# A change to a kernel

A Trainium2 kernel in Tile for eight cores. Each change is traced through the code before it is run; then its result is given, and at the end why.

## The inputs

From the reference program:

~~~python
D_MODEL = 1024
BATCH = 1
SEQ = 1024
DEPTH = 1
MEM_LEN = 256
RMS_EPS = 1e-5
SSM_HEADS = 8
SSM_HEAD_DIM = 64
SSM_WIDTH = SSM_HEADS * SSM_HEAD_DIM
SSM_STATE = 128
SSM_GROUPS = 2
CONV_WIDTH = 4
CHUNK = 128
CONV_CH = SSM_WIDTH + 2 * SSM_GROUPS * SSM_STATE
ATTN_HEADS = 8
KV_HEADS = 2
Q_PER_KV = ATTN_HEADS // KV_HEADS
HEAD_DIM = 64
ATTN_WIDTH = ATTN_HEADS * HEAD_DIM
KV_WIDTH = KV_HEADS * HEAD_DIM
WINDOW = 128
BLOCK = WINDOW
QKV_COLS = ATTN_WIDTH + 2 * KV_WIDTH
MIX_WIDTH = SSM_WIDTH + ATTN_WIDTH
IN_COLS = SSM_WIDTH + CONV_CH + SSM_HEADS + QKV_COLS
REL_BUCKETS = 32
REL_MAX_DIST = 128
CROSS_HEADS = 4
CROSS_HEAD_DIM = 128
CROSS_WIDTH = CROSS_HEADS * CROSS_HEAD_DIM
N_EXPERTS = 32
TOP_K = 4
D_FF = D_MODEL
SWIGLU_ALPHA = 1.702
SWIGLU_LIMIT = 7.0
MOE_BLOCK = 128
kernel_name = "hybrid_ssd_swa_sink_t5_memxattn_moe"
_drawn_inputs = setup_float32
def setup_float32(seed: int = 0) -> dict:
    key = jax.random.key(0)
    ks = iter(jax.random.split(key, 40))
    L = DEPTH
    f32 = jnp.float32
    def nrm(shape, scale):
        return jax.random.normal(next(ks), shape, f32) * scale
    def gain(shape):
        return 1.0 + nrm(shape, 0.05)
    dt0 = jnp.exp(jax.random.uniform(next(ks), (L, SSM_HEADS), f32)
                  * (math.log(0.1) - math.log(0.001)) + math.log(0.001))
    dt_bias = dt0 + jnp.log(-jnp.expm1(-dt0))
    a_log = jnp.log(jax.random.uniform(next(ks), (L, SSM_HEADS), f32, minval=1.0, maxval=16.0))
    return {
        "x": nrm((BATCH, SEQ, D_MODEL), 1.0),
        "mem": nrm((BATCH, MEM_LEN, D_MODEL), 1.0),
        "g_mix": gain((L, D_MODEL)),
        "w_in": nrm((L, D_MODEL, IN_COLS), D_MODEL ** -0.5),
        "b_qkv": nrm((L, QKV_COLS), 0.02),
        "conv_w": nrm((L, CONV_WIDTH, CONV_CH), CONV_WIDTH ** -0.5),
        "conv_b": nrm((L, CONV_CH), 0.02),
        "dt_bias": dt_bias,
        "a_log": a_log,
        "d_skip": gain((L, SSM_HEADS)),
        "g_ssm_out": gain((L, SSM_WIDTH)),
        "attn_sinks": nrm((L, ATTN_HEADS), 0.5),
        "rel_bias": nrm((REL_BUCKETS, ATTN_HEADS), 0.5),
        "w_out": nrm((L, MIX_WIDTH, D_MODEL), MIX_WIDTH ** -0.5),
        "b_out": nrm((L, D_MODEL), 0.02),
        "g_cross": gain((L, D_MODEL)),
        "g_mem": gain((L, D_MODEL)),
        "w_q_cross": nrm((L, D_MODEL, CROSS_WIDTH), D_MODEL ** -0.5),
        "w_kv_cross": nrm((L, D_MODEL, 2 * CROSS_WIDTH), D_MODEL ** -0.5),
        "w_o_cross": nrm((L, CROSS_WIDTH, D_MODEL), CROSS_WIDTH ** -0.5),
        "g_ffn": gain((L, D_MODEL)),
        "w_router": nrm((L, D_MODEL, N_EXPERTS), D_MODEL ** -0.5),
        "b_router": nrm((L, N_EXPERTS), 0.01),
        "w1": nrm((L, N_EXPERTS, D_MODEL, 2 * D_FF), D_MODEL ** -0.5),
        "b1": nrm((L, N_EXPERTS, 2 * D_FF), 0.01),
        "w2": nrm((L, N_EXPERTS, D_FF, D_MODEL), D_FF ** -0.5),
        "b2": nrm((L, N_EXPERTS, D_MODEL), 0.01),
        "g_final": gain((D_MODEL,)),
    }
def setup_float32(seed=0):
    import zlib
    import numpy as np
    out = dict(_drawn_inputs(seed))
    spreads = {}
    factors = {'attn_sinks': 7.283, 'g_cross': 3.336, 'b1': 8.0, 'b2': 8.0}
    for name, (base, spread) in spreads.items():
        noise = np.random.default_rng([zlib.crc32(name.encode()), seed]).standard_normal(out[name].shape)
        drawn = base * np.exp(spread * noise) if base else spread * noise
        out[name] = jnp.asarray(drawn.astype(out[name].dtype))
    for name, factor in factors.items():
        out[name] = (out[name] * factor).astype(out[name].dtype)
    return out
def setup_inputs():
    return {k: jnp.asarray(v).astype(jnp.bfloat16) for k, v in setup_float32(0).items()}
~~~

## The kernel

This version passes the check below. Parts that the changes do not touch are left out, as marked.

~~~python
import math
import numpy as np
import ml_dtypes
import concourse.bass as bass
from concourse import mybir
F32 = mybir.dt.float32
BF = mybir.dt.bfloat16
H = mybir.dt.float16
I32 = mybir.dt.int32
U32 = mybir.dt.uint32
AF = mybir.ActivationFunctionType
OP = mybir.AluOpType
AX = mybir.AxisListType
ET = mybir.EngineType
P = 128
NEG = -1.0e30
CAP = 256
GROUPS = [list(range(8))]
ALL = ("core_a", "core_b", "hbm")
def input_shard_spec():
    return {
        "w_kv_cross": (None, None, ALL),
        "w1": (None, ALL, None, None),
        "b1": (None, ALL, None),
        "w2": (None, ALL, None, None),
        "b2": (None, ALL, None),
    }
def _t5_bucket(d):
    d = np.maximum(d, 0)
    ratio = np.maximum(d, 16).astype(np.float32) / np.float32(16)
    large = 16 + (np.log(ratio) / np.float32(math.log(8.0)) * np.float32(16)).astype(np.int32)
    return np.where(d < 16, d, np.minimum(large, 31))
def _tables():
    bf = ml_dtypes.bfloat16
    i = np.arange(P)
    ident = np.eye(P, dtype=np.float32)
    tri_le = (i[:, None] <= i[None, :]).astype(np.float32)
    tri_lt = (i[:, None] < i[None, :]).astype(np.float32)
    iota = np.broadcast_to(np.arange(CAP, dtype=np.float32), (P, CAP))
    tok = np.zeros((P, 8, 3), np.float32)
    tok[:, :, 0] = i[:, None]
    tok[:, :, 1] = 128 * np.arange(8)[None, :]
    tok[:, :, 2] = 1
    cb = np.concatenate([ident, tri_le, tri_lt, np.ones((P, P)), iota, tok.reshape(P, 24), ident[::-1], NEG * (1 - tri_le)], axis=1).astype(bf)
    slot = i[:, None] + 128.0 * np.arange(8)[None, :]
    cf = np.concatenate([ident, tri_le, np.ones((P, P)), slot], axis=1).astype(np.float32)
    j = np.arange(384)
    dist = 255 - j
    ok = (dist >= 0) & (dist < 128)
    oh = np.zeros((33, 384), np.float32)
    b = _t5_bucket(dist)
    for c in range(384):
        if ok[c]:
            oh[b[c], c] = 1
        else:
            oh[32, c] = NEG
    pt = np.zeros((8, 76), np.float32)
    for c in range(8):
        pt[c, 0] = float(c > 0)
        pt[c, 1] = 0.0 if c > 0 else NEG
        m = np.zeros((8, 8), np.float32)
        for cp in range(8):
            for jj in range(8):
                m[cp, jj] = float(cp < jj < c)
        pt[c, 2:66] = m.reshape(-1)
        pt[c, 66:74] = (np.arange(8) < c)
    return cb, cf, oh.astype(bf), pt
def kernel(tc, ins, outs):
    nc = tc.nc
    V, S, G, T = nc.vector, nc.scalar, nc.gpsimd, nc.tensor
    out = outs[0]
    cb_np, cf_np, oh_np, pt_np = _tables()
    cb_d = nc.inline_tensor(cb_np, name="cb_const")
    ch_d = nc.inline_tensor(np.eye(P, dtype=np.float16), name="ch_const")
    cf_d = nc.inline_tensor(cf_np, name="cf_const")
    oh_d = nc.inline_tensor(oh_np, name="oh_const")
    pt_d = nc.inline_tensor(pt_np, name="pid_const")
    toep_d = nc.dram_tensor("toep", [8, 384], BF)
    u3_all = nc.dram_tensor("u3_all", [1024, 1024], BF)
    part_d = nc.dram_tensor("moe_part", [1024 + 2 * P, 1024], BF)
    from contextlib import ExitStack
    es = ExitStack()
    cst = es.enter_context(tc.tile_pool(name="cst", bufs=1))
    ew = es.enter_context(tc.tile_pool(name="ew", bufs=1))
    ps = es.enter_context(tc.psum_pool(name="ps", bufs=1))
    s1 = ExitStack()
    p1 = s1.enter_context(tc.tile_pool(name="p1", bufs=1))
    sA = ExitStack()
    pA = sA.enter_context(tc.tile_pool(name="pA", bufs=1))
    def ps_tile(shape, dt, tag, bufs):
        return ps.tile(shape, dt, tag=tag, bufs=bufs, name=f"ps_{tag}")
    def tp(shape, dt=BF):
        return ps_tile(shape, dt, "tp", 2)
    def mm(shape=(P, 512), dt=F32):
        return ps_tile(list(shape), dt, "mm", 4)
    def sm(shape, dt=F32):
        return ps_tile(list(shape), dt, "sm", 2)
    def after(dma, ins_):
        tc.add_manual_dep(dma.ins, ins_.ins.name, mybir.DependencyInfo(mybir.DependencyClass.Sync, mybir.DependencyReason.DATA), reason="load order")
    pid_sp = nc.sync.partition_id()
    x2d = ins["x"].rearrange("b s d -> (b s) d")
    xx = pA.tile([P, 2, 1024], BF, name="xx", tag="xx")
    x_prev, x_own = xx[:, 0, :], xx[:, 1, :]
    nc.sync.dma_start(out=x_own, in_=x2d[bass.ds(pid_sp * 128, 128), :])
    prev_row = nc.sync.snap((pid_sp + 7) % 8 * 128)
    nc.sync.dma_start(out=x_prev, in_=x2d[bass.ds(prev_row, 128), :])
    cb = cst.tile([P, cb_np.shape[1]], BF, name="cb")
    nc.scalar.dma_start(out=cb[:], in_=cb_d[:, :])
    rows = pA.tile([40, P], BF, name="rows")
    rowl = pA.tile([24, P], BF, name="rowl")
    def ld(q, r, k, n=8, t=None):
        q.dma_start(out=(rows if t is None else t)[r:r + n, :], in_=ins[k].rearrange("l (k p) -> (l k) p" if n == 8 else "l j (k p) -> (l j k) p", p=P))
    ld(nc.scalar, 0, "g_mix")
    cf = cst.tile([P, cf_np.shape[1]], F32, name="cf")
    nc.scalar.dma_start(out=cf[:], in_=cf_d[:, :])
    ld(nc.scalar, 8, "conv_w", 32)
    identh = cst.tile([P, P], H, name="identh")
    nc.scalar.dma_start(out=identh[:], in_=ch_d[:, :])
    convb = p1.tile([8, P], BF, name="convb")
    nc.scalar.dma_start(out=convb[:], in_=ins["conv_b"].rearrange("l (k p) -> (l k) p", p=P))
    bc8 = p1.tile([P, 4, 8], BF, name="bc8")
    def ld8(q, i, k):
        q.dma_start(out=bc8[:, i, :], in_=ins[k][0:1, :].to_broadcast([P, 8]))
    ld8(nc.scalar, 0, "dt_bias")
    ld8(nc.scalar, 1, "a_log")
    pt = cst.tile([P, 76], F32, name="pt")
    nc.sync.dma_start(out=pt[:], in_=pt_d[bass.ds(pid_sp, 1), :].to_broadcast([P, 76]))
    identb, trib_le, trib_lt, onesb = (cb[:, k * P:(k + 1) * P] for k in range(4))
    iota = cb[:, 512:512 + CAP]
    tokc = cb[:, 512 + CAP:512 + CAP + 24].rearrange("p (r c) -> p r c", c=3)
    flip = cb[:, 536 + CAP:664 + CAP]
    negm = cb[:, 664 + CAP:792 + CAP]
    identf, trif_le, onesf = (cf[:, k * P:(k + 1) * P] for k in range(3))
    slotf = cf[:, 384:392]
    prevflag, negflag = pt[:, 0:1], pt[:, 1:2]
    m1 = pt[:, 2:66].rearrange("p (c j) -> p c j", c=8)
    valid = pt[:, 66:74]
    w_in = pA.tile([P, 8, 2312], BF, name="w_in")
    wi = ins["w_in"].rearrange("l (k p) c -> p (l k) c", p=P)
    SP = nc.sync
    SP.dma_start(out=w_in[:, :, 1024:1544], in_=wi[:, :, 1024:1544])
    for r, k in ((0, "g_mem"), (8, "g_ffn"), (16, "g_cross")):
        ld(SP, r, k, t=rowl)
    SP.dma_start(out=w_in[:, :, 512:1024], in_=wi[:, :, 512:1024])
    mem = pA.tile([P, 2, 1024], BF, name="mem")
    SP.dma_start(out=mem[:], in_=ins["mem"].rearrange("b (t p) d -> p (b t) d", p=P))
    w_kv = pA.tile([P, 8, 128], BF, name="w_kv")
    SP.dma_start(out=w_kv[:], in_=ins["w_kv_cross"].rearrange("l (k p) c -> p (l k) c", p=P))
    reltab = pA.tile([33, 8], BF, name="reltab")
    V.memset(reltab[:], 1.0)
    SP.dma_start(out=reltab[0:32, :], in_=ins["rel_bias"][:, :])
    oh = pA.tile([33, 384], BF, name="oh")
    SP.dma_start(out=oh[:], in_=oh_d[:, :])
    SP.dma_start(out=w_in[:, :, 1544:2312], in_=wi[:, :, 1544:2312])
    row1 = p1.tile([1, 768], BF, name="row1")
    SP.dma_start(out=row1[:], in_=ins["b_qkv"][:, :])
    b_out = p1.tile([8, P], BF, name="b_out")
    SP.dma_start(out=b_out[:], in_=ins["b_out"].rearrange("l (k p) -> (l k) p", p=P))
    b_q, b_k, b_v = row1[:, 0:512], row1[:, 512:640], row1[:, 640:768]
    ld8(SP, 2, "d_skip")
    ld8(SP, 3, "attn_sinks")
    SP.dma_start(out=w_in[:, :, 0:512], in_=wi[:, :, 0:512])
    w_out = p1.tile([P, 8, 1024], BF, name="w_out")
    g_ssm = p1.tile([P, 512], BF, name="g_ssm")
    SP.dma_start(out=g_ssm[:], in_=ins["g_ssm_out"][0:1, :].to_broadcast([P, 512]))
    rows2 = pA.tile([32, P], BF, name="rows2")
    SP.dma_start(out=rows2[:], in_=ins["b2"].rearrange("l e (k p) -> (l e k) p", p=P))
    b1rows = pA.tile([32, 256], BF, name="b1rows")
    SP.dma_start(out=b1rows[:], in_=ins["b1"].rearrange("l e (k c) -> (l e k) c", c=256))
    SP.dma_start(out=w_out[:], in_=ins["w_out"].rearrange("l (k p) c -> p (l k) c", p=P))
    def load_w1(e, pool=None, bufs=2):
        t = (pool or ew).tile([P, 8, 2048], BF, tag="w1", bufs=bufs, name="w1t")
        v = ins["w1"][0, e].rearrange("(k p) c -> p k c", p=P)
        return t, [nc.sync.dma_start(out=t[:, k:k + 2, :], in_=v[:, k:k + 2, :]) for k in (0, 2, 4, 6)]
    def load_w2(e, pool=None, bufs=1, t=None):
        if t is None:
            t = (pool or ew).tile([P, 8, 1024], BF, tag="w2", bufs=bufs, name="w2t")
        v = ins["w2"][0, e].rearrange("(k p) c -> p k c", p=P)
        return t, [nc.sync.dma_start(out=t[:, k:k + 4, :], in_=v[:, k:k + 4, :]) for k in (0, 4)]
    mhalf = cst.tile([P, 1], F32, name="mhalf")
    V.memset(mhalf[:], -0.5)
    junk = cst.tile([P, 512], BF, name="junk")
    def rstd_of(ss, n, name, eps=1e-5):
        w = ss.shape[1]
        a = cst.tile([P, w], F32, name=name + "_ms")
        V.tensor_scalar(a[:], ss, 1.0 / n, eps, OP.mult, OP.add)
        r = cst.tile([P, w], F32, name=name + "_rstd")
        G.tensor_tensor(r[:], a[:], mhalf[:].to_broadcast([P, w]), OP.pow)
        return r
    def sumsq(src, name, w=1, cols=1024):
        ss = cst.tile([P, w], F32, name=name + "_ss")
        for i in range(w):
            S.activation(junk[:, :cols], src[:, i * cols:(i + 1) * cols], AF.Square, accum_out=ss[:, i:i + 1])
        return ss
    uT = pA.tile([P, 8, 256], H, name="uT")
    xn = pA.tile([P, 2, 1024], H, name="xn", tag="xn")
    dump = xn[:].bitcast(BF)
    ssx = cst.tile([P, 2], F32, name="x_ss")
    S.activation(dump[:, 1, :], x_own, AF.Square, accum_out=ssx[:, 1:2])
    V.scalar_tensor_tensor(dump[:, 0, :], x_prev, 1.0, x_prev, OP.mult, OP.mult, accum_out=ssx[:, 0:1])
    rx = rstd_of(ssx[:], 1024, "x")
    rx0 = cst.tile([P, 1], F32, name="rx0")
    V.tensor_tensor(rx0[:], rx[:, 0:1], prevflag, OP.mult)
    def vecs(t, n, name):
        v = cst.tile([P, n], F32, name=name)
        p = tp([P, n])
        T.transpose(p[:], t[:], identb[0:n, 0:n])
        V.tensor_copy(v[:], p[:])
        return v
    vec = vecs(rows, 40, "vec")
    vg_mix = vec[:, 0:8]
    vch = cst.tile([P, 32], F32, name="vch")
    V.tensor_scalar(vch[:], vec[:, 8:40], 0.5, None, OP.mult)
    vcw = vch[:].rearrange("p (j k) -> p j k", j=4)
    def ident_rows(rs, w, name, pool):
        p = sm([P, w, P])
        for i in range(w):
            T.matmul(p[:, i, :], rs[:, i:i + 1].to_broadcast([P, P]), identf)
        o = pool.tile([P, w, P], F32, name=name + "_b")
        V.tensor_copy(o[:], p[:])
        return o
    V.tensor_scalar(xn[:, 1, :], x_own, rx[:, 1:2], None, OP.mult)
    V.tensor_scalar(xn[:, 0, :], x_prev, rx0[:], None, OP.mult)
    def norm_T(dst, src, gain):
        for hv in range(4):
            p = tp([P, 2, 256], H)
            for q in range(2):
                k = hv * 2 + q
                for t in range(2):
                    T.transpose(p[:, q, t * P:(t + 1) * P], src[:, t, k * P:(k + 1) * P], identh[:])
            for q in range(2):
                k = hv * 2 + q
                if hv % 2:
                    S.mul(dst[:, k, :], p[:, q, :], gain[:, k:k + 1])
                else:
                    V.tensor_scalar(dst[:, k, :], p[:, q, :], gain[:, k:k + 1], None, OP.mult)
    norm_T(uT, xn, vg_mix)
    own = slice(128, 256)
    p = sm([P, 8])
    for k in range(8):
        T.matmul(p[:], uT[:, k, own], w_in[:, k, 1536:1544], start=(k == 0), stop=(k == 7))
    dtr = p1.tile([P, 8], F32, name="dtr")
    V.tensor_tensor(dtr[:], p[:], bc8[:, 0, :], OP.add)
    ab = p1.tile([P, 8], F32, name="ab")
    S.activation(ab[:], dtr[:], AF.Abs)
    S.activation(ab[:], ab[:], AF.Exp, scale=-1.0)
    ah = p1.tile([P, 8], F32, name="ah")
    S.activation(ah[:], bc8[:, 1, :], AF.Exp)
    S.activation(ab[:], ab[:], AF.Ln, bias=1.0)
    dt = p1.tile([P, 8], F32, name="dt")
    V.scalar_tensor_tensor(dt[:], dtr[:], 0.0, ab[:], OP.max, OP.add)
    a = p1.tile([P, 8], F32, name="a")
    V.scalar_tensor_tensor(a[:], ah[:], -1.0, dt[:], OP.mult, OP.mult)
    xbc = p1.tile([P, 8, P], H, name="xbc")
    halfid = cst.tile([8, 8], BF, name="halfid")
    V.tensor_scalar(halfid[:], identb[0:8, 0:8], 0.5, None, OP.mult)
    def conv(tiles):
        dg = pA.tile([P, 2, 4, P], H, name="dg", tag="dg", bufs=2)
        xr = pA.tile([P, 2, 132], H, name="xr", tag="xr", bufs=2)
        th = pA.tile([P, 2, P], F32, name="th", tag="th", bufs=2)
        for i, c in enumerate(tiles):
            for j in range(4):
                V.tensor_scalar(dg[:, i, j, :], identh[:], vcw[:, j, c:c + 1], None, OP.mult)
        p = mm([P, 2, 256])
        for i, c in enumerate(tiles):
            for k in range(8):
                T.matmul(p[:, i, 0:131], w_in[:, k, 512 + c * P:512 + (c + 1) * P], uT[:, k, 125:256], start=(k == 0), stop=(k == 7))
        S.copy(xr[:, :, 0:131], p[:, :, 0:131])
        p = mm([P, 2, P])
        for i, c in enumerate(tiles):
            T.matmul(p[:, i, :], convb[:], halfid[:, c:c + 1].to_broadcast([8, P]), start=True, stop=False)
            for j in range(4):
                T.matmul(p[:, i, :], dg[:, i, j, :], xr[:, i, j:j + P], start=False, stop=(j == 3))
        c0, c1 = tiles[0], tiles[-1] + 1
        S.activation(th[:], p[:], AF.Tanh)
        V.scalar_tensor_tensor(xbc[:, c0:c1, :], th[:], 1.0, p[:], OP.add, OP.mult)
    conv((4, 5))
    vecl = vecs(rowl, 24, "vecl")
    xT = p1.tile([P, 8, P], BF, name="xT")
    p = tp([P, 8, P])
    for k in range(8):
        T.transpose(p[:, k, :], x_own[:, k * P:(k + 1) * P], identb)
    S.copy(xT[:], p[:])
    vg_mem, vg_ffn, vg_cross = (vecl[:, k:k + 8] for k in (0, 8, 16))
    conv((0, 1))
    conv((2, 3))
    mT = pA.tile([P, 8, 256], H, name="mT", tag="xx")
    mn = pA.tile([P, 2, 1024], H, name="mn", tag="xn")
    dump = mn[:].bitcast(BF)
    ssm = cst.tile([P, 2], F32, name="m_ss")
    for t in range(2):
        S.activation(dump[:, t, :], mem[:, t, :], AF.Square, accum_out=ssm[:, t:t + 1])
    rm = rstd_of(ssm[:], 1024, "m")
    for t in range(2):
        V.tensor_scalar(mn[:, t, :], mem[:, t, :], rm[:, t:t + 1], None, OP.mult)
    norm_T(mT, mn, vg_mem)
    kvp = mm()
    for k in range(8):
        T.matmul(kvp[:, 0:256], w_kv[:, k, :], mT[:, k, :], start=(k == 0), stop=(k == 7))
    kv_mine = pA.tile([P, 256], H, name="kv_mine")
    S.copy(kv_mine[:], kvp[:, 0:256])
    p = sm([P, 16])
    T.matmul(p[:, 0:8], trif_le, a[:])
    T.matmul(p[:, 8:16], onesf, a[:])
    acs = p1.tile([P, 16], F32, name="acs")
    V.tensor_copy(acs[:], p[:])
    tot = acs[:, 8:16]
    eacs = p1.tile([P, 8], F32, name="eacs")
    S.activation(eacs[:], acs[:, 0:8], AF.Exp)
    wend = p1.tile([P, 8], F32, name="wend")
    V.tensor_tensor(wend[:], tot, acs[:, 0:8], OP.subtract)
    S.activation(wend[:], wend[:], AF.Exp)
    V.tensor_tensor(wend[:], wend[:], dt[:], OP.mult)
    p = tp([P, 6, P], H)
    for c in (4, 5, 0, 1, 2, 3):
        T.transpose(p[:, c, :], xbc[:, c, :], identh[:])
    xsT = p1.tile([P, 6, P], H, name="xsT")
    S.copy(xsT[:], p[:])
    xs = xsT[:, 0:4, :].rearrange("p a b -> p (a b)").rearrange("p (h d) -> p h d", h=8)
    xde = p1.tile([P, 8, 64], BF, name="xde")
    V.tensor_tensor(xde[:], xs, wend[:].unsqueeze(2).to_broadcast([P, 8, 64]), OP.mult)
    pay = p1.tile([P, 528], BF, name="pay")
    p = mm()
    for g in range(2):
        T.matmul(p[:, g * 256:(g + 1) * 256], xsT[:, 4 + g, :], xde[:, g * 4:(g + 1) * 4, :].rearrange("p h d -> p (h d)"))
    S.copy(pay[:, 0:512], p[:])
    V.tensor_copy(pay[:, 512:528].bitcast(F32), tot)
    pay_all = p1.tile([P, 8, 528], BF, name="pay_all")
    kv_all = p1.tile([P, 8, 256], H, name="kv_all")
    with tc.collective(replica_groups=GROUPS, shared_outs=[pay_all[:], kv_all[:]], sems=2) as cc:
        i1 = cc.remote_dma_broadcast_einops(pay_all[:], pay[:], remote_sem=cc.sems[0], repeat="R p f -> S p R f")
        i2 = cc.remote_dma_broadcast_einops(kv_all[:], kv_mine[:], remote_sem=cc.sems[1], repeat="R p f -> S p R f")
        cc.wait_inc(cc.sems[0], i1, acquire=[pay_all[:]])
        cc.wait_inc(cc.sems[1], i2, acquire=[kv_all[:]])
    toth = p1.tile([P, 8, 8], F32, name="toth")
    last_small = V.tensor_copy(toth[:], pay_all[:, :, 512:528].bitcast(F32))
# ... lines 337 to 340 left out
        after(d, last_small)
    conv((6, 7))
    rxb = ident_rows(rx[:, 1:2], 1, "x", p1)
    bp = sm([8, 384])
    T.matmul(bp[:], reltab[:], oh[:])
    btab = pA.tile([8, 384], BF, name="btab")
    V.tensor_copy(btab[:], bp[:])
    nc.scalar.dma_start(out=toep_d[:, :], in_=btab[:])
    bias = p1.tile([P, 8, 256], BF, name="bias")
    tv = toep_d[:, :]
    nc.scalar.dma_start(out=bias[:], in_=bass.AP(tv.tensor, 0, [[1, P], [384, 8], [1, 256]]))
    V.tensor_scalar(bias[:, :, 0:128], bias[:, :, 0:128], negflag, None, OP.add)
    qT = p1.tile([P, 4, P], H, name="qT")
    p = mm([P, 4, P])
    for c in range(4):
        for k in range(8):
# ... lines 357 to 359 left out
    kT = p1.tile([P, 2, 256], H, name="kT")
    p = mm([P, 2, 256])
    for k in range(8):
        T.matmul(p[:, 0, :], w_in[:, k, 2056:2184], uT[:, k, :], start=(k == 0), stop=False)
    T.matmul(p[:, 0, :], b_k, onesb[0:1, 0:1].to_broadcast([1, 256]), start=False, stop=True)
    for g in range(2):
        for hf in range(2):
            (S.copy if g else V.tensor_copy)(kT[hf * 64:hf * 64 + 64, g, :], p[g * 64:g * 64 + 64, 0, :])
    vt = p1.tile([P, 2, P], H, name="vt")
    p = mm()
    for b in range(2):
        for k in range(8):
            T.matmul(p[:, b * P:(b + 1) * P], uT[:, k, b * P:(b + 1) * P], w_in[:, k, 2184:2312], start=(k == 0), stop=False)
        T.matmul(p[:, b * P:(b + 1) * P], onesb[0:1, :], b_v, start=False, stop=True)
    S.copy(vt[:], p[:, 0:256].rearrange("p (a b) -> p a b", a=2))
    pz = mm()
    for k in range(8):
        T.matmul(pz[:], uT[:, k, own], w_in[:, k, 0:512], start=(k == 0), stop=(k == 7))
    tz = p1.tile([P, 512], F32, name="tz")
# ... lines 379 to 384 left out
    vec2 = cst.tile([P, 96], F32, name="vec2")
    V.tensor_copy(vec2[:], vec2_ps[:, 0:96])
    vb2, vb1g = vec2[:, 0:32], vec2[:, 32:64]
    vb1l = cst.tile([P, 32], F32, name="vb1l")
# ... lines 389 to 391 left out
    pB = sB.enter_context(tc.tile_pool(name="pB", bufs=1, reuse_waits="tile"))
    w_q = pB.tile([P, 8, 512], BF, name="w_q")
    nc.sync.dma_start(out=w_q[:], in_=ins["w_q_cross"].rearrange("l (k p) c -> p (l k) c", p=P))
    w_o = pB.tile([P, 4, 1024], BF, name="w_o")
    nc.sync.dma_start(out=w_o[:], in_=ins["w_o_cross"].rearrange("l (k p) c -> p (l k) c", p=P))
    w_r = pB.tile([P, 8, 32], BF, name="w_r")
    nc.sync.dma_start(out=w_r[:], in_=ins["w_router"].rearrange("l (k p) c -> p (l k) c", p=P))
    b_rt = pB.tile([P, 32], BF, name="b_rt")
    nc.sync.dma_start(out=b_rt[:], in_=ins["b_router"][0:1, :].to_broadcast([P, 32]))
    g_ffn = pB.tile([P, 1024], BF, name="g_ffn")
    nc.sync.dma_start(out=g_ffn[:], in_=ins["g_ffn"][0:1, :].to_broadcast([P, 1024]))
    gfin_ap = ins["g_final"][:].unsqueeze(0)
    g_fin = cst.tile([P, 1024], BF, name="bc_g_final")
# ... lines 405 to 407 left out
    zt = pB.tile([P, 256], BF, name="zt")
# ... lines 409 to 413 left out
    gwr = pB.tile([P, 8, 32], F32, name="gwr")
    for k in range(8):
        G.tensor_scalar(gwr[:, k, :], w_r[:, k, :], vg_ffn[:, k:k + 1], None, OP.mult)
    tmp = pB.tile([P, 8, 8, 8], F32, name="lwt", tag="u3")
    V.tensor_tensor(tmp[:], toth[:].rearrange("p j h -> p h j").unsqueeze(1).to_broadcast([P, 8, 8, 8]),
                    m1.unsqueeze(2).to_broadcast([P, 8, 8, 8]), OP.mult)
    lw = pB.tile([P, 8, 8], F32, name="lw")
# ... lines 421 to 423 left out
    hin = pB.tile([P, 8, 8, 64], BF, name="hin", tag="b8")
    for c in range(8):
        (G if c in (1, 4, 7) else V).tensor_tensor(hin[:, c], pay_all[:, c, 0:512].rearrange("p (h d) -> p h d", h=8), lw[:, c, :].unsqueeze(2).to_broadcast([P, 8, 64]), OP.mult)
    nacs = pB.tile([P, 8], F32, name="nacs")
    V.tensor_scalar(nacs[:], acs[:, 0:8], -1.0, None, OP.mult)
    dec = pB.tile([P, 8, P], F32, name="dec", tag="f4")
# ... lines 430 to 436 left out
    xdt = pB.tile([P, 8, 64], BF, name="xdt")
# ... lines 438 to 441 left out
    mt = pB.tile([P, 8, P], BF, name="mt")
    for g in range(2):
        V.tensor_tensor(mt[:, g * 4:(g + 1) * 4, :], dec[:, g * 4:(g + 1) * 4, :], cbp[:, g, :].unsqueeze(1).to_broadcast([P, 4, P]), OP.mult)
    yd = mm([P, 8, 64])
    for h in range(8):
        T.matmul(yd[:, h, :], mt[:, h, :], xdt[:, h, :])
    ds = pB.tile([P, 8], F32, name="ds")
    V.tensor_copy(ds[:], bc8[:, 2, :])
    y = pB.tile([P, 8, 64], F32, name="y")
    G.tensor_tensor(y[:], xs, ds[:].unsqueeze(2).to_broadcast([P, 8, 64]), OP.mult)
    V.tensor_tensor(y[:], y[:], yd[:], OP.add)
    yf = y[:].rearrange("p h d -> p (h d)")
    G.tensor_tensor(yf, yf, tz[:], OP.mult)
    te = pB.tile([P, 8, 64], F32, name="te", tag="te")
    G.tensor_tensor(te[:], tz[:].rearrange("p (h d) -> p h d", h=8), eacs[:].unsqueeze(2).to_broadcast([P, 8, 64]), OP.mult)
    yT = pB.tile([P, 8, P], H, name="yT")
    yo = mm()
    for g in range(2):
        for c in range(8):
            T.matmul(yo[:, g * 256:(g + 1) * 256], xbc[:, 6 + g, :], hin[:, c, g * 4:(g + 1) * 4, :].rearrange("p h d -> p (h d)"), start=(c == 0), stop=(c == 7))
    yt = pB.tile([P, 8, 64], F32, name="yt")
    V.tensor_tensor(yt[:], yo[:].rearrange("p (h d) -> p h d", h=8), te[:], OP.mult)
    V.tensor_tensor(y[:], y[:], yt[:], OP.add)
    ssy = sumsq(yf, "y", 2, 256)
    ry = rstd_of(ssy[:], 256, "y", 4e-5)
    yb = pB.tile([P, 512], H, name="yb", tag="q1")
    for g in range(2):
        V.scalar_tensor_tensor(yb[:, g * 256:(g + 1) * 256], yf[:, g * 256:(g + 1) * 256], ry[:, g:g + 1], g_ssm[:, g * 256:(g + 1) * 256], OP.mult, OP.mult)
    p = tp([P, 4, P], H)
    for c in range(4):
        T.transpose(p[:, c, :], yb[:, c * P:(c + 1) * P], identh[:])
    V.tensor_copy(yT[:, 0:4, :], p[:])
    sinkf = pB.tile([P, 8], F32, name="sinkf")
    V.tensor_copy(sinkf[:], bc8[:, 3, :])
    mx = pB.tile([P, 8], F32, name="mx")
    nmx = pB.tile([P, 8], F32, name="nmx")
    den = pB.tile([P, 8], F32, name="den")
    es_ = pB.tile([P, 8], F32, name="esink")
    pr = pB.tile([P, 8, 256], H, name="pr", tag="b4")
    prT = pB.tile([P, 8, 2, P], H, name="prT", tag="b4t")
    for h0 in (0, 1, 4, 5):
        p = mm([P, 2, 256])
        g = h0 // 4
        j = h0 % 2
        s2 = slice(h0, h0 + 3, 2)
        T.matmul(p[:], flip, bias[:, s2, :], start=True, stop=False)
        for i in range(2):
            T.matmul(p[:, i, :], qT[j * 64:(j + 1) * 64, h0 // 2 + i, :], kT[j * 64:(j + 1) * 64, g, :], start=False, stop=(i == 1))
        V.tensor_reduce(mx[:, s2], p[:], AX.X, OP.max)
        V.tensor_tensor(mx[:, s2], mx[:, s2], sinkf[:, s2], OP.max)
# ... lines 492 to 494 left out
        for i in range(2):
            h = h0 + 2 * i
            S.activation(pr[:, h, :], p[:, i, :], AF.Exp, bias=nmx[:, h:h + 1], accum_out=den[:, h:h + 1])
        V.tensor_tensor(den[:, s2], den[:, s2], es_[:, s2], OP.add)
        V.reciprocal(den[:, s2], den[:, s2])
        for h in (h0, h0 + 2):
            V.tensor_scalar(pr[:, h, :], pr[:, h, :], den[:, h:h + 1], None, OP.mult)
        p = tp([P, 2, 2, P], H)
        for i in range(2):
            for b in range(2):
                T.transpose(p[:, i, b, :], pr[:, h0 + 2 * i, b * P:(b + 1) * P], identh[:])
        (S.copy if h0 in (1, 5) else V.tensor_copy)(prT[:, s2], p[:])
    po = mm([P, 4, P])
    for h in range(8):
        g = h // 4
        o = (h % 2) * 64
        for b in range(2):
            T.matmul(po[o:o + 64, h // 2, :], vt[:, b, g * 64:(g + 1) * 64], prT[:, h, b, :], start=(b == 0), stop=(b == 1))
    S.copy(yT[:, 4:8, :], po[:])
    gx = pB.tile([P, 8, P], F32, name="gx", tag="gx")
    G.tensor_tensor(gx[:], vg_cross.unsqueeze(2).to_broadcast([P, 8, P]), rxb[:, 0:1, :].to_broadcast([P, 8, P]), OP.mult)
    hx = pB.tile([P, 2048], F32, name="hx", tag="b8")
    h1T = hx[:, 0:1024].rearrange("p (a b) -> p a b", a=8)
    u2T = hx[:, 1024:1536].bitcast(H).rearrange("p (a b) -> p a b", a=8)
    sqT = hx[:, 1536:2048].bitcast(BF).rearrange("p (a b) -> p a b", a=8)
    for n in range(2):
        p = mm([P, 4, P])
        hs = slice(n * 4, n * 4 + 4)
        T.matmul(p[:].rearrange("p a b -> p (a b)"), identb, xT[:, hs, :].rearrange("p a b -> p (a b)"), start=True, stop=False)
        for d in range(4):
            T.matmul(p[:, d, :], b_out[:], identb[0:8, n * 4 + d:n * 4 + d + 1].to_broadcast([8, P]), start=False, stop=False)
        for d in range(4):
            for k in (4, 5, 6, 7):
                T.matmul(p[:, d, :], w_out[:, k, (n * 4 + d) * P:(n * 4 + d + 1) * P], yT[:, k, :], start=False, stop=False)
        for d in range(4):
            for k in (0, 1, 2, 3):
                T.matmul(p[:, d, :], w_out[:, k, (n * 4 + d) * P:(n * 4 + d + 1) * P], yT[:, k, :], start=False, stop=(d == 3 and k == 3))
        V.tensor_tensor(u2T[:, hs, :], p[:], gx[:, hs, :], OP.mult)
        S.activation(sqT[:, hs, :], p[:], AF.Square)
        S.copy(h1T[:, hs, :], p[:])
    def ssq_tok(sq, name):
        p = sm([P, 1])
        for k in range(8):
            T.matmul(p[:], sq[:, k, :], onesb[:, 0:1], start=(k == 0), stop=(k == 7))
        return rstd_of(p[:], 1024, name)
    vm = pB.tile([P, 2, 512], H, name="vm")
    for t in range(2):
        p = tp([P, 4, P], H)
        for h in range(4):
            T.transpose(p[:, h, :], kv_all[:, 4 + h, t * P:(t + 1) * P], identh[:])
        S.copy(vm[:, t, :], p[:].rearrange("p a b -> p (a b)"))
    qc = pB.tile([P, 4, P], H, name="qc", tag="q1")
    p = mm([P, 4, P])
    for h in range(4):
        for k in range(8):
            T.matmul(p[:, h, :], w_q[:, k, h * P:(h + 1) * P], u2T[:, k, :], start=(k == 0), stop=(k == 7))
    V.tensor_copy(qc[:, 0:2], p[:, 0:2])
    S.copy(qc[:, 2:4], p[:, 2:4])
    r1 = ssq_tok(sqT, "h1")
    irx = pB.tile([P, 1], F32, name="irx")
    V.reciprocal(irx[:], rx[:, 1:2])
    sc = pB.tile([P, 2], F32, name="sc")
    V.scalar_tensor_tensor(sc[:, 0:1], r1[:], 128.0 ** -0.5, irx[:], OP.mult, OP.mult)
    V.tensor_scalar(sc[:, 1:2], sc[:, 0:1], -1.0, None, OP.mult)
    pc = pB.tile([P, 4, 256], H, name="pc", tag="b4")
    pcT = pB.tile([P, 4, 2, P], H, name="pcT", tag="b4t")
    dc = pB.tile([P, 4], F32, name="dc")
    mc = pB.tile([P, 4], F32, name="mc")
    oc = pB.tile([P, 4, P], H, name="oc", tag="o1")
    for hp in range(2):
        p = mm([P, 2, 256])
        s2 = slice(hp * 2, hp * 2 + 2)
        for j in range(2):
            T.matmul(p[:, j, :], qc[:, hp * 2 + j, :], kv_all[:, hp * 2 + j, :])
        V.tensor_reduce(mc[:, s2], p[:], AX.X, OP.max)
        V.tensor_scalar(mc[:, s2], mc[:, s2], sc[:, 1:2], None, OP.mult)
        for j in range(2):
            h = hp * 2 + j
            S.activation(pc[:, h, :], p[:, j, :], AF.Exp, bias=mc[:, h:h + 1], scale=sc[:, 0:1], accum_out=dc[:, h:h + 1])
            V.reciprocal(dc[:, h:h + 1], dc[:, h:h + 1])
            V.tensor_scalar(pc[:, h, :], pc[:, h, :], dc[:, h:h + 1], None, OP.mult)
        p = tp([P, 2, 2, P], H)
        for j in range(2):
            for t in range(2):
                T.transpose(p[:, j, t, :], pc[:, hp * 2 + j, t * P:(t + 1) * P], identh[:])
        V.tensor_copy(pcT[:, s2], p[:])
        p = sm([P, 2, P])
        for j in range(2):
            h = hp * 2 + j
            for t in range(2):
                T.matmul(p[:, j, :], vm[:, t, h * P:(h + 1) * P], pcT[:, h, t, :], start=(t == 0), stop=(t == 1))
        S.copy(oc[:, s2], p[:])
    h2T = pB.tile([P, 8, P], F32, name="h2T", tag="f4")
    sq2 = pB.tile([P, 8, P], BF, name="sq2", tag="te")
    for n in range(2):
        p = mm([P, 4, P])
        hs = slice(n * 4, n * 4 + 4)
        for d in range(4):
            for k in range(4):
                T.matmul(p[:, d, :], w_o[:, k, (n * 4 + d) * P:(n * 4 + d + 1) * P], oc[:, k, :], start=(k == 0), stop=(k == 3))
        V.tensor_tensor(h2T[:, hs, :], p[:], h1T[:, hs, :], OP.add)
        S.activation(sq2[:, hs, :], h2T[:, hs, :], AF.Square)
    p = sm([P, 32])
    for k in range(8):
        T.matmul(p[:], h2T[:, k, :], gwr[:, k, :], start=(k == 0), stop=(k == 7))
    r2 = ssq_tok(sq2, "h2")
    lg = pB.tile([P, 32], F32, name="lg")
    V.scalar_tensor_tensor(lg[:], p[:], r2[:, 0:1], b_rt[:], OP.mult, OP.add)
    m8 = pB.tile([P, 8], F32, name="m8")
    V.max(m8[:], lg[:])
    nm = pB.tile([P, 1], F32, name="nm")
    V.tensor_scalar(nm[:], m8[:, 0:1], -1.0, None, OP.mult)
    ex = pB.tile([P, 32], F32, name="ex")
    S.activation(ex[:], lg[:], AF.Exp, bias=nm[:, 0:1])
    den4 = pB.tile([P, 1], F32, name="den4")
    V.scalar_tensor_tensor(ex[:], lg[:], m8[:, 3:4], ex[:], OP.is_ge, OP.mult, accum_out=den4[:])
    V.reciprocal(den4[:], den4[:])
    gs = pB.tile([P, 8, 4], F32, name="gs")
    V.tensor_scalar(gs[:].rearrange("p s e -> p (s e)"), ex[:], den4[:, 0:1], None, OP.mult)
    h2 = cst.tile([P, 1024], F32, name="h2")
    u3 = pB.tile([P, 1024], BF, name="u3", tag="u3")
# ... lines 616 to 622 left out
    gr = cst.tile([P, 8, 4], F32, name="gr")
# ... lines 624 to 628 left out
    M = cst.tile([P, 12, 4], BF, name="M")
    Ma = cst.tile([P, 12, 4], BF, name="Ma")
    Mc = cst.tile([P, 12, 4], BF, name="Mc")
# ... lines 632 to 641 left out
    pos = cst.tile([P, 8, 4], F32, name="pos")
    V.scalar_tensor_tensor(pos[:], pp[:, 0:32].rearrange("p (r e) -> p r e", r=8), 1.0, M[:, 4:12, :], OP.add, OP.mult)
    V.tensor_scalar(pos[:], pos[:], -1.0, None, OP.add)
    cnt = cst.tile([P, 4], F32, name="cnt")
    V.tensor_scalar(cnt[:], pp[:, 32:36], 1.0, float(CAP), OP.max, OP.min)
    cnti = cst.tile([P, 4], I32, name="cnti")
    V.tensor_copy(cnti[:], cnt[:])
    rhs = cst.tile([P, 4, 8, 5], BF, name="rhs")
# ... lines 650 to 657 left out
    ew2 = sW.enter_context(tc.tile_pool(name="ew2", bufs=1, reuse_waits="tile"))
    w2b = ew2.tile([P, 8, 1024], BF, tag="w2", bufs=2, name="w2t")
    wk = sW.enter_context(tc.tile_pool(name="wk", bufs=1, reuse_waits="tile"))
    sl = cst.tile([P, 2], F32, name="sl")
    V.tensor_scalar(sl[:], slotf[:, 0:2], 1024.0, None, OP.add)
    gid = [cst.tile([P, 2], I32, name=f"gid{e}") for e in range(4)]
    sid = [cst.tile([P, 2], I32, name=f"sid{e}") for e in range(4)]
    gate = [cst.tile([P, 2], F32, name=f"gate{e}") for e in range(4)]
    def dispatch(e):
        st = wk.tile([P, 8, CAP], BF, tag="st", bufs=1, name="st")
# ... lines 668 to 673 left out
        inf = wk.tile([P, 2, 5], F32, tag="inf", bufs=2, name="inf")
        V.tensor_copy(inf[:], pi[:])
        gidf = wk.tile([P, 2], F32, tag="gidf", bufs=2, name="gidf")
# ... lines 677 to 679 left out
    def dispatch2(e, inf, gidf):
        trash = wk.tile([P, 2], F32, tag="trash", bufs=2, name="trash")
        G.tensor_scalar(trash[:], inf[:, :, 2], -1.0, 1.0, OP.mult, OP.add)
        G.tensor_tensor(trash[:], trash[:], sl[:], OP.mult)
        G.tensor_tensor(trash[:], trash[:], gidf[:], OP.add)
        G.tensor_copy(sid[e][:], trash[:])
        G.tensor_tensor(gate[e][:], inf[:, :, 3], inf[:, :, 4], OP.add)
    xgT = [wk.tile([P, 8, CAP], BF, tag="xgT", bufs=3, name="xgT") for e in range(3)]
    xgs = {}
    def gather(e):
        r = None
        for t in range(2):
            xg = wk.tile([P, 1024], BF, tag="xg", bufs=4, name="xg")
            r = G.indirect_dma_start(out=xg[:], out_offset=None, in_=u3_all[:, :],
                                     in_offset=bass.IndirectOffsetOnAxis(ap=gid[e][:, t:t + 1].bitcast(U32), axis=0))
            xgs[e, t] = xg
        return r
    def tin(e):
        if e == 3:
            xgT.append(wk.tile([P, 8, CAP], BF, tag="xgT", bufs=3, name="xgT"))
        for t in range(2):
            p = tp([P, 8, P])
            for k in range(8):
                T.transpose(p[:, k, :], xgs[e, t][:, k * P:(k + 1) * P], identb)
            S.copy(xgT[e][:, :, t * P:(t + 1) * P], p[:])
    ENG = {ET.PE: T, ET.DVE: V, ET.Activation: S, ET.Pool: G}
# ... lines 706 to 716 left out
    def chain(t, ds_):
        for d in ds_:
            after(d, queue[-2])
            queue.append(d)
        return t
# ... lines 722 to 725 left out
    yTe = [wk.tile([P, 8, CAP], BF, name=f"yTe{i}") for i in range(2)]
    sc_ = wk.tile([P, 11, CAP], H, name="sc_")
# ... lines 728 to 732 left out
    hTs = [wk.tile([P, 8, CAP], BF, name=f"hT{i}") for i in range(2)]
# ... lines 734 to 736 left out
        def finish(f):
            gb, lb, ub = glt[f % 3]
            tc.keep_in_program_order(V.scalar_tensor_tensor(hT[:, f, :], lb, -6.0, ub, OP.max, OP.mult))
# ... lines 740 to 755 left out
    def tout(e, hv):
        p = tp([P, 2, 4, P])
        for t in range(2):
            if hv == 0:
                ygs[e, t] = wk.tile([P, 1024], BF, tag="yg", bufs=2, name="yg")
            for d in range(4):
                T.transpose(p[:, t, d, :], yTe[e % 2][:, hv * 4 + d, t * P:(t + 1) * P], identb)
        for t in range(2):
            V.tensor_scalar(ygs[e, t][:, hv * 512:(hv + 1) * 512], p[:, t].rearrange("p a b -> p (a b)"), gate[e][:, t:t + 1], None, OP.mult)
            if hv == 1:
                G.indirect_dma_start(out=part_d[:, :], out_offset=bass.IndirectOffsetOnAxis(ap=sid[e][:, t:t + 1].bitcast(U32), axis=0),
                                     in_=ygs[e, t][:], in_offset=None, compute_op=OP.add)
    def ffn2(e):
        sh = {k: v.shape_register(e) for k, v in ENG.items()}
        for d in range(8):
            p = mm()
            for f in range(8):
                T.matmul(p[:, 0:CAP].shape_from_register(sh[ET.PE]), w2t[e][:, f, d * P:(d + 1) * P], hTs[e % 2][:, f, :].shape_from_register(sh[ET.PE]), start=(f == 0), stop=(f == 7))
            S.activation(yTe[e % 2][:, d, :].shape_from_register(sh[ET.Activation]), p[:, 0:CAP].shape_from_register(sh[ET.Activation]), AF.Identity, bias=vb2[:, e * 8 + d:e * 8 + d + 1])
            if d == 5:
                tout(e, 0)
# ... lines 777 to 801 left out
    fin = es.enter_context(tc.tile_pool(name="fin", bufs=1, reuse_waits="tile"))
    ma = [fin.tile([P, 8, 512], BF, name=f"ma{n}") for n in range(2)]
    h3 = fin.tile([P, 1024], F32, name="h3")
    ss3 = fin.tile([P, 2], F32, name="ss3")
# ... lines 806 to 818 left out
    of = [fin.tile([P, 512], BF, name=f"of{n}") for n in range(2)]
    oa = [fin.tile([P, 8, 512], BF, name=f"oa{n}") for n in range(2)]
# ... lines 821 to 832 left out
~~~

## The check

Each version is built for the chip and then run in the instruction-level simulator with its race detector on. The run must end, and the outputs must be finite and agree with the reference within bounds. A version can fail by a data race, a semaphore race, a deadlock, NaN or inf, wrong values, a read of memory that it has not written, or a refusal by the build. The simulator fills memory that was never written with NaN and refuses most reads of bytes that still belong to an earlier tile. Tile gives a tile its slot at its first write; tiles of one tag take their slots in the order in which the code first writes them, while other ready work may be reordered; a deadlock over slots is found when the kernel is built.

## Change 1, to the kernel above

~~~diff
--- before.py
+++ after.py
@@ -41,7 +41,8 @@
     tok[:, :, 0] = i[:, None]
     tok[:, :, 1] = 128 * np.arange(8)[None, :]
     tok[:, :, 2] = 1
-    cb = np.concatenate([ident, tri_le, tri_lt, np.ones((P, P)), iota, tok.reshape(P, 24), ident[::-1], NEG * (1 - tri_le)], axis=1).astype(bf)
+    cb = np.concatenate([ident, tri_le, tri_lt, np.ones((P, P)), iota, tok.reshape(P, 24), ident[::-1], NEG * (1 - tri_le), np.zeros((P, P))], axis=1).astype(bf)
+    cb[:, -P:] = ident.astype(np.float16).view(bf)
     slot = i[:, None] + 128.0 * np.arange(8)[None, :]
     cf = np.concatenate([ident, tri_le, np.ones((P, P)), slot], axis=1).astype(np.float32)
     j = np.arange(384)
@@ -71,7 +72,6 @@
     out = outs[0]
     cb_np, cf_np, oh_np, pt_np = _tables()
     cb_d = nc.inline_tensor(cb_np, name="cb_const")
-    ch_d = nc.inline_tensor(np.eye(P, dtype=np.float16), name="ch_const")
     cf_d = nc.inline_tensor(cf_np, name="cf_const")
     oh_d = nc.inline_tensor(oh_np, name="oh_const")
     pt_d = nc.inline_tensor(pt_np, name="pid_const")
@@ -114,22 +114,23 @@
     cf = cst.tile([P, cf_np.shape[1]], F32, name="cf")
     nc.scalar.dma_start(out=cf[:], in_=cf_d[:, :])
     ld(nc.scalar, 8, "conv_w", 32)
-    identh = cst.tile([P, P], H, name="identh")
-    nc.scalar.dma_start(out=identh[:], in_=ch_d[:, :])
+    warm = cst.tile([P, 1], F32, name="warm")
+    V.memset(warm[:], 1.0)
+    S.activation(warm[:], warm[:], AF.Ln)
     convb = p1.tile([8, P], BF, name="convb")
-    nc.scalar.dma_start(out=convb[:], in_=ins["conv_b"].rearrange("l (k p) -> (l k) p", p=P))
+    G.dma_start(out=convb[:], in_=ins["conv_b"].rearrange("l (k p) -> (l k) p", p=P))
     bc8 = p1.tile([P, 4, 8], BF, name="bc8")
     def ld8(q, i, k):
         q.dma_start(out=bc8[:, i, :], in_=ins[k][0:1, :].to_broadcast([P, 8]))
-    ld8(nc.scalar, 0, "dt_bias")
-    ld8(nc.scalar, 1, "a_log")
+    ld8(G, 0, "dt_bias")
+    ld8(G, 1, "a_log")
     pt = cst.tile([P, 76], F32, name="pt")
-    nc.sync.dma_start(out=pt[:], in_=pt_d[bass.ds(pid_sp, 1), :].to_broadcast([P, 76]))
     identb, trib_le, trib_lt, onesb = (cb[:, k * P:(k + 1) * P] for k in range(4))
     iota = cb[:, 512:512 + CAP]
     tokc = cb[:, 512 + CAP:512 + CAP + 24].rearrange("p (r c) -> p r c", c=3)
     flip = cb[:, 536 + CAP:664 + CAP]
     negm = cb[:, 664 + CAP:792 + CAP]
+    identh = cb[:, 792 + CAP:920 + CAP].bitcast(H)
     identf, trif_le, onesf = (cf[:, k * P:(k + 1) * P] for k in range(3))
     slotf = cf[:, 384:392]
     prevflag, negflag = pt[:, 0:1], pt[:, 1:2]
@@ -139,8 +140,9 @@
     wi = ins["w_in"].rearrange("l (k p) c -> p (l k) c", p=P)
     SP = nc.sync
     SP.dma_start(out=w_in[:, :, 1024:1544], in_=wi[:, :, 1024:1544])
+    nc.sync.dma_start(out=pt[:], in_=pt_d[bass.ds(pid_sp, 1), :].to_broadcast([P, 76]))
     for r, k in ((0, "g_mem"), (8, "g_ffn"), (16, "g_cross")):
-        ld(SP, r, k, t=rowl)
+        ld(G, r, k, t=rowl)
     SP.dma_start(out=w_in[:, :, 512:1024], in_=wi[:, :, 512:1024])
     mem = pA.tile([P, 2, 1024], BF, name="mem")
     SP.dma_start(out=mem[:], in_=ins["mem"].rearrange("b (t p) d -> p (b t) d", p=P))
@@ -167,7 +169,6 @@
     SP.dma_start(out=rows2[:], in_=ins["b2"].rearrange("l e (k p) -> (l e k) p", p=P))
     b1rows = pA.tile([32, 256], BF, name="b1rows")
     SP.dma_start(out=b1rows[:], in_=ins["b1"].rearrange("l e (k c) -> (l e k) c", c=256))
-    SP.dma_start(out=w_out[:], in_=ins["w_out"].rearrange("l (k p) c -> p (l k) c", p=P))
     def load_w1(e, pool=None, bufs=2):
         t = (pool or ew).tile([P, 8, 2048], BF, tag="w1", bufs=bufs, name="w1t")
         v = ins["w1"][0, e].rearrange("(k p) c -> p k c", p=P)
@@ -227,7 +228,7 @@
             for q in range(2):
                 k = hv * 2 + q
                 for t in range(2):
-                    T.transpose(p[:, q, t * P:(t + 1) * P], src[:, t, k * P:(k + 1) * P], identh[:])
+                    T.transpose(p[:, q, t * P:(t + 1) * P], src[:, t, k * P:(k + 1) * P], identh)
             for q in range(2):
                 k = hv * 2 + q
                 if hv % 2:
@@ -260,7 +261,7 @@
         th = pA.tile([P, 2, P], F32, name="th", tag="th", bufs=2)
         for i, c in enumerate(tiles):
             for j in range(4):
-                V.tensor_scalar(dg[:, i, j, :], identh[:], vcw[:, j, c:c + 1], None, OP.mult)
+                V.tensor_scalar(dg[:, i, j, :], identh, vcw[:, j, c:c + 1], None, OP.mult)
         p = mm([P, 2, 256])
         for i, c in enumerate(tiles):
             for k in range(8):
@@ -276,29 +277,18 @@
         V.scalar_tensor_tensor(xbc[:, c0:c1, :], th[:], 1.0, p[:], OP.add, OP.mult)
     conv((4, 5))
     vecl = vecs(rowl, 24, "vecl")
-    xT = p1.tile([P, 8, P], BF, name="xT")
-    p = tp([P, 8, P])
-    for k in range(8):
-        T.transpose(p[:, k, :], x_own[:, k * P:(k + 1) * P], identb)
-    S.copy(xT[:], p[:])
     vg_mem, vg_ffn, vg_cross = (vecl[:, k:k + 8] for k in (0, 8, 16))
+    bp = sm([8, 384])
+    T.matmul(bp[:], reltab[:], oh[:])
+    btab = pA.tile([8, 384], BF, name="btab")
+    V.tensor_copy(btab[:], bp[:])
+    SP.dma_start(out=toep_d[:, :], in_=btab[:])
+    bias = p1.tile([P, 8, 256], BF, name="bias")
+    tv = toep_d[:, :]
+    SP.dma_start(out=bias[:], in_=bass.AP(tv.tensor, 0, [[1, P], [384, 8], [1, 256]]))
+    SP.dma_start(out=w_out[:], in_=ins["w_out"].rearrange("l (k p) c -> p (l k) c", p=P))
     conv((0, 1))
     conv((2, 3))
-    mT = pA.tile([P, 8, 256], H, name="mT", tag="xx")
-    mn = pA.tile([P, 2, 1024], H, name="mn", tag="xn")
-    dump = mn[:].bitcast(BF)
-    ssm = cst.tile([P, 2], F32, name="m_ss")
-    for t in range(2):
-        S.activation(dump[:, t, :], mem[:, t, :], AF.Square, accum_out=ssm[:, t:t + 1])
-    rm = rstd_of(ssm[:], 1024, "m")
-    for t in range(2):
-        V.tensor_scalar(mn[:, t, :], mem[:, t, :], rm[:, t:t + 1], None, OP.mult)
-    norm_T(mT, mn, vg_mem)
-    kvp = mm()
-    for k in range(8):
-        T.matmul(kvp[:, 0:256], w_kv[:, k, :], mT[:, k, :], start=(k == 0), stop=(k == 7))
-    kv_mine = pA.tile([P, 256], H, name="kv_mine")
-    S.copy(kv_mine[:], kvp[:, 0:256])
     p = sm([P, 16])
     T.matmul(p[:, 0:8], trif_le, a[:])
     T.matmul(p[:, 8:16], onesf, a[:])
@@ -313,7 +303,7 @@
     V.tensor_tensor(wend[:], wend[:], dt[:], OP.mult)
     p = tp([P, 6, P], H)
     for c in (4, 5, 0, 1, 2, 3):
-        T.transpose(p[:, c, :], xbc[:, c, :], identh[:])
+        T.transpose(p[:, c, :], xbc[:, c, :], identh)
     xsT = p1.tile([P, 6, P], H, name="xsT")
     S.copy(xsT[:], p[:])
     xs = xsT[:, 0:4, :].rearrange("p a b -> p (a b)").rearrange("p (h d) -> p h d", h=8)
@@ -325,10 +315,30 @@
         T.matmul(p[:, g * 256:(g + 1) * 256], xsT[:, 4 + g, :], xde[:, g * 4:(g + 1) * 4, :].rearrange("p h d -> p (h d)"))
     S.copy(pay[:, 0:512], p[:])
     V.tensor_copy(pay[:, 512:528].bitcast(F32), tot)
+    xT = p1.tile([P, 8, P], BF, name="xT")
+    p = tp([P, 8, P])
+    for k in range(8):
+        T.transpose(p[:, k, :], x_own[:, k * P:(k + 1) * P], identb)
+    S.copy(xT[:], p[:])
     pay_all = p1.tile([P, 8, 528], BF, name="pay_all")
     kv_all = p1.tile([P, 8, 256], H, name="kv_all")
     with tc.collective(replica_groups=GROUPS, shared_outs=[pay_all[:], kv_all[:]], sems=2) as cc:
         i1 = cc.remote_dma_broadcast_einops(pay_all[:], pay[:], remote_sem=cc.sems[0], repeat="R p f -> S p R f")
+        mT = pA.tile([P, 8, 256], H, name="mT", tag="xx")
+        mn = pA.tile([P, 2, 1024], H, name="mn", tag="xn")
+        dump = mn[:].bitcast(BF)
+        ssm = cst.tile([P, 2], F32, name="m_ss")
+        for t in range(2):
+            S.activation(dump[:, t, :], mem[:, t, :], AF.Square, accum_out=ssm[:, t:t + 1])
+        rm = rstd_of(ssm[:], 1024, "m")
+        for t in range(2):
+            V.tensor_scalar(mn[:, t, :], mem[:, t, :], rm[:, t:t + 1], None, OP.mult)
+        norm_T(mT, mn, vg_mem)
+        kvp = mm()
+        for k in range(8):
+            T.matmul(kvp[:, 0:256], w_kv[:, k, :], mT[:, k, :], start=(k == 0), stop=(k == 7))
+        kv_mine = pA.tile([P, 256], H, name="kv_mine")
+        S.copy(kv_mine[:], kvp[:, 0:256])
         i2 = cc.remote_dma_broadcast_einops(kv_all[:], kv_mine[:], remote_sem=cc.sems[1], repeat="R p f -> S p R f")
         cc.wait_inc(cc.sems[0], i1, acquire=[pay_all[:]])
         cc.wait_inc(cc.sems[1], i2, acquire=[kv_all[:]])
@@ -341,14 +351,6 @@
         after(d, last_small)
     conv((6, 7))
     rxb = ident_rows(rx[:, 1:2], 1, "x", p1)
-    bp = sm([8, 384])
-    T.matmul(bp[:], reltab[:], oh[:])
-    btab = pA.tile([8, 384], BF, name="btab")
-    V.tensor_copy(btab[:], bp[:])
-    nc.scalar.dma_start(out=toep_d[:, :], in_=btab[:])
-    bias = p1.tile([P, 8, 256], BF, name="bias")
-    tv = toep_d[:, :]
-    nc.scalar.dma_start(out=bias[:], in_=bass.AP(tv.tensor, 0, [[1, P], [384, 8], [1, 256]]))
     V.tensor_scalar(bias[:, :, 0:128], bias[:, :, 0:128], negflag, None, OP.add)
     qT = p1.tile([P, 4, P], H, name="qT")
     p = mm([P, 4, P])
@@ -469,7 +471,7 @@
         V.scalar_tensor_tensor(yb[:, g * 256:(g + 1) * 256], yf[:, g * 256:(g + 1) * 256], ry[:, g:g + 1], g_ssm[:, g * 256:(g + 1) * 256], OP.mult, OP.mult)
     p = tp([P, 4, P], H)
     for c in range(4):
-        T.transpose(p[:, c, :], yb[:, c * P:(c + 1) * P], identh[:])
+        T.transpose(p[:, c, :], yb[:, c * P:(c + 1) * P], identh)
     V.tensor_copy(yT[:, 0:4, :], p[:])
     sinkf = pB.tile([P, 8], F32, name="sinkf")
     V.tensor_copy(sinkf[:], bc8[:, 3, :])
@@ -502,7 +504,7 @@
         p = tp([P, 2, 2, P], H)
         for i in range(2):
             for b in range(2):
-                T.transpose(p[:, i, b, :], pr[:, h0 + 2 * i, b * P:(b + 1) * P], identh[:])
+                T.transpose(p[:, i, b, :], pr[:, h0 + 2 * i, b * P:(b + 1) * P], identh)
         (S.copy if h0 in (1, 5) else V.tensor_copy)(prT[:, s2], p[:])
     po = mm([P, 4, P])
     for h in range(8):
@@ -541,7 +543,7 @@
     for t in range(2):
         p = tp([P, 4, P], H)
         for h in range(4):
-            T.transpose(p[:, h, :], kv_all[:, 4 + h, t * P:(t + 1) * P], identh[:])
+            T.transpose(p[:, h, :], kv_all[:, 4 + h, t * P:(t + 1) * P], identh)
         S.copy(vm[:, t, :], p[:].rearrange("p a b -> p (a b)"))
     qc = pB.tile([P, 4, P], H, name="qc", tag="q1")
     p = mm([P, 4, P])
@@ -576,7 +578,7 @@
         p = tp([P, 2, 2, P], H)
         for j in range(2):
             for t in range(2):
-                T.transpose(p[:, j, t, :], pc[:, hp * 2 + j, t * P:(t + 1) * P], identh[:])
+                T.transpose(p[:, j, t, :], pc[:, hp * 2 + j, t * P:(t + 1) * P], identh)
         V.tensor_copy(pcT[:, s2], p[:])
         p = sm([P, 2, P])
         for j in range(2):
~~~

### Trace

1. Hunks in order.
 - `_tables`: `cb` gains 128 columns holding fp16 identity bits, and `ch_d` goes.
 - The tile `identh` goes; `warm` [P,1] appears in `cst` with a memset and an in-place Ln.
 - `convb`, `bc8` rows 0 and 1, and the three `rowl` loads move to the GpSimd queue. The `pt` load moves after the first `w_in` piece.
 - `identh` becomes a bitcast view of `cb`; its users drop `[:]`.
 - The `w_out` load moves later on SP. `bp`/`btab`/`toep_d`/`bias` move from after the collective to after `conv((4, 5))`, with DMAs on SP.
 - The `mT`/`mn`/`kvp`/`kv_mine` block moves between `i1` and `i2`. `xT` moves to just after `pay`. PSUM tags tp, sm and mm are reordered.

2. The `cb` width. Old columns: 4·128 + 256 + 24 + 128 + 128 = 1048. With the new block the width is 1176. The view `cb[:, 792 + CAP:920 + CAP]` is 1048:1176, exactly the last 128 columns, and `cb[:, -P:]` fills the same ones. The fp16 value 1.0 is 0x3C00. `.astype(np.float16).view(bf)` keeps the bits because both types have 2 bytes, and it runs after `.astype(bf)`, so no conversion touches it. Read as bf16 the word is finite. The older slices (iota, tokc, flip, negm) keep their offsets.

3. Is the bitcast operand legal? It starts at byte 2096 of the tile's row, a multiple of 2, which meets the element-start rule in the Trainium skill's SBUF page. It steps one row in dim 0 over 128 partitions. The transposes with it use fp16 sources (`xn`, `mn`, `xbc`, `yb`, `pr`, `kv_all`, `pc`) and fp16 PSUM outputs, as before. Its bytes are written by the whole-tile DMA `cb[:]` from `cb_d`, ahead of any reader, and the view belongs to the tile `cb`, so the dependency falls on that DMA. Transposes that use `identb` keep bf16 sources.

4. `warm`: the memset writes all [P,1] on VectorE, then Ln reads and writes it on ScalarE. Ln of 1.0 is 0. Nothing else reads `warm`, so no value changes. The `cst` sum loses the 256-byte `identh`, gains 256 bytes in `cb` and a few more for `warm`; growth is small.

5. DMAs on GpSimd: `convb` is [8,128] bf16 from bf16 `conv_b`; `bc8[:, 0, :]` and `bc8[:, 1, :]` are bf16 broadcasts; `rowl` rows 0:8, 8:16 and 16:24 are bf16. There is no cast and no transpose, so SWDGE serves them. Could a reader come first? Readers are `bc8[:, 0, :]` in `dtr`, `convb` in `conv`, and `rowl` in `vecs(rowl, 24, ...)`, all later in the code; Tile waits on the writer's completion from its recorded access. All 24 rows are written before the transpose of `rowl`. SP still writes `bc8` rows 2 and 3, which are disjoint bytes.

6. `pt` now loads after one `w_in` piece. Its first reader is `rx0` through `prevflag`, further down. `negflag` and `m1` come later still.

7. The bias block. Do its inputs precede it? `reltab` is memset whole and then rows 0:32 are overwritten by DMA; `oh` is a full DMA; both are earlier in SP's order. `bp` is [8,384] fp32 = 1536 bytes, inside a bank. The sm tag has two slots: the first use is the dt product (read by `dtr`), the second `bp` (read by `btab`), the third `p = sm([P, 16])`, which waits for the `dtr` read, already earlier. No cycle there.

8. The DRAM round trip: `SP.dma_start(out=toep_d[:, :], in_=btab[:])` followed by a read of `toep_d` on the same queue. The DMA page says one queue does not order a read after a write, so the completion wait is needed. The read AP is built on `tv.tensor`, the same DRAM tensor; its last element is 127 + 7·384 + 255 = 3070, below 3072. Tile records a RAW dependency on that tensor and emits the semaphore wait on SP. Does that wait block SP against something that `btab` needs? `btab` needs `reltab` and `oh`, issued earlier. If SP waits here, only `w_out` and later loads are late, and the matmul, copy and DMA before it do not need those. `w_out` is read first at the mixing product, far later.

9. `bias` is then changed in place by `V.tensor_scalar(bias[:, :, 0:128], ... negflag ...)`, which stays after the collective, and the attention loop reads it after that. Both orders follow the code.

10. Tag "xx": `mT` takes the slot of `xx`. The printed readers of `xx` are the sums of squares, the two `xn` scalings and the `xT` transposes. `xT` moved too, but sits before the collective, so it still precedes `mT`'s first write in `norm_T`. `x_own` has no later printed reader. Tag "xn": `mn` follows `norm_T(uT, xn, vg_mix)`. `dump` is rebound to `mn`, and each half is scratch that is overwritten by the scaling of the same half after its Square.

11. PSUM names: `p` for `pay` is copied by `S.copy(pay[:, 0:512], p[:])` before `p = tp([P, 8, P])`. The `xT` tile is 8·128·2 = 2048 bytes, one bank. tp order is `xsT`, `xT`, then four norm tiles, each read by its evacuation before the slot two further on. `kvp` takes an mm slot after `pay`; four slots suffice.

12. Compute inside `with tc.collective`. Does `i2` have its source? `S.copy(kv_mine[:], kvp[:, 0:256])` stands just before it. Could `i1` and the block wait on each other? `i1` reads only `pay`; the block needs `mem`, `w_kv`, `vg_mem` and the GpSimd `pow` in `rstd_of`. None reads `pay_all` or `kv_all`, and both `wait_inc` calls come after `i2`. If GpSimd issues `i1`, the `pow` behind it waits at least until `pay` exists; a cycle through `pay` would need `pay` to depend on `mn`, and it does not. Each semaphore still has one broadcast and one wait. The Trainium skill does not say whether a collective block admits ordinary instructions; nothing printed forbids it.

13. Across cores: a peer enters, sends `pay`, and computes `kv_mine` before its `i2`. Every core does the same steps in the same order, so core 0's wait on `sems[1]` is met once all eight finish the block, with no core needing another's `kv_all` first.

14. Weighing: no value changes and no lost order was found. The riskiest new access is the compute block between the two broadcasts, with `mT` taking the slot of `xx`; the `xT` copy placed before the collective and `kv_mine` written before `i2` close it. Left-out lines 337–340 stand before `after(d, last_small)`, which hangs loads on `last_small`, whose line is unchanged. The remaining doubt is a builder check on the collective block. A pass is expected.

Verdict before the run: it passes the check (chance of passing: 80 in 100).

### Result

The version passed the check.

## Why change 1 passed

A near version deadlocked:

~~~text
concourse.bass_interp.DeadlockException: Deadlock detected!
Tile mT_408 (needed by I-424, InstTensorScalarPtr from kernel.py::237) is waiting for a slot of tag 'xx' of pool 'pA' (bufs=1); all of that tag's slots are held by xx_111.
Tile ps_tp_433 (needed by I-434, InstMatmult from kernel.py::231) is waiting for a slot of tag 'tp' of pool 'ps' (bufs=2); all of that tag's slots are held by ps_tp_419, ps_tp_426.
If the tiles on a line above must be live at the same time, raise bufs= for their tag or give some of them another tag.
[cut]
~~~

From that version to this one:

~~~diff
--- before.py
+++ after.py
@@ -316,4 +316,9 @@
     S.copy(pay[:, 0:512], p[:])
     V.tensor_copy(pay[:, 512:528].bitcast(F32), tot)
+    xT = p1.tile([P, 8, P], BF, name="xT")
+    p = tp([P, 8, P])
+    for k in range(8):
+        T.transpose(p[:, k, :], x_own[:, k * P:(k + 1) * P], identb)
+    S.copy(xT[:], p[:])
     pay_all = p1.tile([P, 8, 528], BF, name="pay_all")
     kv_all = p1.tile([P, 8, 256], H, name="kv_all")
@@ -347,9 +352,4 @@
     conv((6, 7))
     rxb = ident_rows(rx[:, 1:2], 1, "x", p1)
-    xT = p1.tile([P, 8, P], BF, name="xT")
-    p = tp([P, 8, P])
-    for k in range(8):
-        T.transpose(p[:, k, :], x_own[:, k * P:(k + 1) * P], identb)
-    S.copy(xT[:], p[:])
     V.tensor_scalar(bias[:, :, 0:128], bias[:, :, 0:128], negflag, None, OP.add)
     qT = p1.tile([P, 4, P], H, name="qT")
~~~

The likeliest break was the slot of tag `"xx"` in `pA` (one slot), which `mT` takes over from `xx`. `xx` is released only after its last reader, and the `xT` transposes read `x_own`, a view of `xx`. In this version that block, ending in `S.copy(xT[:], p[:])`, stands before the collective, so all printed readers of `xx` precede the first write of `mT` in `norm_T(mT, mn, vg_mem)`.

In the near version the block stood after `rxb = ident_rows(...)`, behind `norm_T`. The message says `mT_408`, needed by I-424, waits for the slot held by `xx_111`, and `ps_tp_433` waits while `ps_tp_419` and `ps_tp_426` hold both `tp` slots. These two are likely the first `norm_T` tiles, whose evacuations write `mT`. The `xT` tile is also of tag `tp` and came later in the code, so it could not be written before the remaining norm tiles: `mT` waited for `xx`, `xx` for the `xT` transposes, those for a `tp` slot, and that slot for `mT`.

The rule, a tile taking its slot at first write and tags being first written in code order, is the check's statement; the message shows the waits. In the kernel before the change, `xT` stood before `conv((0, 1))`, ahead of `mT`.

On a chip. No chip run of this version is shown, and a pass in the simulator leaves that open.

The trace in hindsight. Step 10 decided it: it listed the printed readers of `xx` and placed the `xT` block before `mT`'s first write. Step 11 gave the `tp` order, `xsT`, `xT`, four norm tiles; the near version put the norm tiles ahead of `xT`, and that is the other half of its cycle. The recounted figures hold: 1048 and 1176 columns, byte 2096, 1536 bytes for `bp`, index 3070 below 3072, 2048 bytes for the `xT` tile. No conclusion of a step is false here, but the list of readers in step 5 is incomplete: it leaves out `ah`, which reads `bc8[:, 1, :]`, also later in the code than its load. The result settles the doubt of steps 12 and 14 about ordinary instructions inside `with tc.collective`, for the build and simulator only. Step 14 touches left-out lines for `last_small` without resting on them.

To carry over. When a block that first writes a tile in a one-slot tag is moved, check that every reader of the tag's earlier tile stands before it in the code, and that those readers do not need a PSUM slot queued behind the moved block's own tiles.
